# A change to a kernel

A Trainium2 kernel in Tile. Each change is traced through the code before it is run; then its result is given, and at the end why.

## The inputs

From the reference program:

~~~python
D_MODEL = 1024
BATCH = 1
SEQ = 2048
DEPTH = 1
N_META = 16
BLOCK = 128
PAD = BLOCK - N_META
HEAD_DIM = 64
SB_HEADS = 8
SB_WIDTH = SB_HEADS * HEAD_DIM
SWA_Q_HEADS = 16
SWA_KV_HEADS = 2
SWA_GROUP = SWA_Q_HEADS // SWA_KV_HEADS
SWA_WIDTH = SWA_Q_HEADS * HEAD_DIM
SWA_KV_WIDTH = SWA_KV_HEADS * HEAD_DIM
WINDOW = 128
ROPE_THETA = 10000.0
RMS_EPS = 1e-6
SPLITS = (SB_WIDTH, SB_WIDTH, SB_WIDTH, SWA_WIDTH, SWA_KV_WIDTH, SWA_KV_WIDTH, SB_WIDTH, SWA_WIDTH, D_MODEL, D_MODEL)
IN_COLS = sum(SPLITS)
kernel_name = "hybrid_stickbreak_swa_sink_gated"
_drawn_inputs = setup_inputs
def setup_inputs(seed: int = 0) -> dict:
    key = jax.random.key(seed)
    ks = jax.random.split(key, 10)
    f32 = jnp.float32
    x = jax.random.normal(ks[0], (BATCH, SEQ, D_MODEL), f32)
    meta_tokens = jax.random.normal(ks[1], (N_META, D_MODEL), f32)
    norm_gain = 1.0 + 0.02 * jax.random.normal(ks[2], (DEPTH, D_MODEL), f32)
    w_in = jax.random.normal(ks[3], (DEPTH, D_MODEL, IN_COLS), f32) * D_MODEL ** -0.5
    w_branch_sb = jax.random.normal(ks[4], (DEPTH, SB_WIDTH, D_MODEL), f32) * SB_WIDTH ** -0.5
    w_branch_swa = jax.random.normal(ks[5], (DEPTH, SWA_WIDTH, D_MODEL), f32) * SWA_WIDTH ** -0.5
    w_out = jax.random.normal(ks[6], (DEPTH, D_MODEL, D_MODEL), f32) * D_MODEL ** -0.5
    attn_sinks = jax.random.normal(ks[7], (DEPTH, SWA_Q_HEADS), f32)
    final_norm_gain = 1.0 + 0.02 * jax.random.normal(ks[8], (D_MODEL,), f32)
    return {"x": x, "meta_tokens": meta_tokens, "norm_gain": norm_gain, "w_in": w_in,
            "w_branch_sb": w_branch_sb, "w_branch_swa": w_branch_swa, "w_out": w_out,
            "attn_sinks": attn_sinks, "final_norm_gain": final_norm_gain}
def setup_inputs(seed=0):
    import zlib
    import numpy as np
    out = dict(_drawn_inputs(seed))
    spreads = {}
    factors = {'meta_tokens': 4.942, 'norm_gain': 8.0, 'attn_sinks': 8.0, 'final_norm_gain': 3.0}
    for name, (base, spread) in spreads.items():
        noise = np.random.default_rng([zlib.crc32(name.encode()), seed]).standard_normal(out[name].shape)
        drawn = base * np.exp(spread * noise) if base else spread * noise
        out[name] = __import__('jax').numpy.asarray(drawn.astype(out[name].dtype))
    for name, factor in factors.items():
        out[name] = (out[name] * factor).astype(out[name].dtype)
    return out
~~~

## The kernel

This version passes the check below. Parts that the changes do not touch are left out, as marked.

~~~python
from contextlib import ExitStack
import concourse.bass as bass
import concourse.tile as tile
from concourse import mybir
from concourse._compat import with_exitstack
F32 = mybir.dt.float32
F32R = mybir.dt.float32r
I32 = mybir.dt.int32
BF16 = mybir.dt.bfloat16
AF = mybir.ActivationFunctionType
ALU = mybir.AluOpType
AX = mybir.AxisListType
PSUM = bass.MemoryType.PSUM
DRAM = bass.MemoryType.DRAM
P = 128
D = 1024
KT = D // P
SEQ = 2048
NM = 16
GT = 512
RW = GT + NM
NB = SEQ // P
EPS = 1e-6
LT = 5
REST = ((11, 14), (16, 18))
PLAIN = 18
XS = 4
QB = 4
MID = 3
XP = (3, 7)
HS = True
SR = (1.05, 1.09)
ULAG = 3
AB = 6
QW = 6.0
C_SBQ, C_SBK, C_SBV, C_SWQ, C_SWK, C_SWV, C_SBZ, C_SWZ, C_GSB, C_GSW = (
    0, 512, 1024, 1536, 2560, 2688, 2816, 3328, 4352, 5376)
def f32(ap):
    return ap.bitcast(F32)
@with_exitstack
def tile_kernel(ctx, tc, x, xt, meta, metat, gain, w_in, w_sb, w_sw, w_out, sinks, fgain,
                cost, sint, ident_c, sel_c, out):
    nc = tc.nc
    V, A, G, T = nc.vector, nc.scalar, nc.gpsimd, nc.tensor
    def DMA(dst, src):
        nc.sync.dma_start(*(t.bitcast(F32) if t.dtype == F32R else t for t in (dst, src)))
    ctx.enter_context(tc.manual_schedule(engines={mybir.EngineType.PE}))
    cp = ctx.enter_context(tc.tile_pool(name="const", bufs=1, side="left"))
    dp = ctx.enter_context(tc.tile_pool(name="dram", bufs=1, space=DRAM))
    pp = ctx.enter_context(tc.tile_pool(name="ps", bufs=1, space=PSUM))
    def ps(tag):
        return pp.tile([P, 512], F32, tag=tag, name="ps_" + tag, bufs={"g": 2, "z": 2, "zm": 1, "t": 2, "o": 1}[tag])
    A.preload_act_table_set("natural_log_exp_and_others")
    ident = cp.tile([P, P], F32, name="ident")
    gn = cp.tile([P, KT], F32, name="gn")
    sel = cp.tile([P, 2, P], I32, name="sel")
    skb = cp.tile([P, 16], F32, name="skb")
    def late_consts():
        for i in range(2):
            DMA(sel[:, i, :], sel_c)
        DMA(skb, sinks.to_broadcast([P, 16]))
    vm = cp.tile([P, 4, P], F32R, name="vm")
    wm = [cp.tile([P, GT], F32R, name=f"wm{i}") for i in range(2)]
    vn = cp.tile([P, 4], F32, name="vn")
    vf = cp.tile([P, 16], F32, name="vf")
    mx = cp.tile([P, KT, 48], F32R, name="mx")
    mcs = cp.tile([P, 40], F32, name="mcs")
    for t in (vm, mx):
        V.memset(f32(t), 0.0)
    def dram(name, shape, dt=F32):
        return dp.tile(shape, dt, tag=name, name=name)
# ... lines 72 to 84 left out
    def split(h, l, src):
        if hsplit[0]:
            A.copy(h, src)
        else:
            G.tensor_scalar(h, src, 1.0, 1.0, op0=ALU.mult, op1=ALU.mult)
        (V if vsplit[0] else G).tensor_tensor(l, src, f32(h), op=ALU.subtract)
    def evac_split(h, l, acc, scale=1.0):
        A.activation(h, acc, AF.Copy, scale=scale)
        V.scalar_tensor_tensor(l, acc, scale, f32(h), op0=ALU.mult, op1=ALU.subtract)
    def rsqrt(r, ssq, pool, mid=lambda: None, t=None):
        V.tensor_scalar(ssq, ssq, 1.0 / D, EPS, op0=ALU.mult, op1=ALU.add)
        A.activation(r, ssq, AF.Ln)
        A.activation(r, r, AF.Exp, scale=-0.5)
        mid()
        if t is None:
            t = pool.tile([P, 4], F32, tag="nwt", name="nwt", bufs=2)[:r.shape[0], :r.shape[1]]
        V.tensor_tensor(t, r, r, op=ALU.mult)
        V.tensor_tensor(t, t, ssq, op=ALU.mult)
        V.tensor_scalar(t, t, -0.5, 1.5, op0=ALU.mult, op1=ALU.add)
        V.tensor_tensor(r, r, t, op=ALU.mult)
# ... lines 105 to 119 left out
    def chain(*gens):
        for g in gens:
            yield from g
    def drain(*gens):
        for _ in chain(*gens):
            pass
    wp = ctx.enter_context(tc.tile_pool(name="w", bufs=1, side="right"))
    kept = {}
    put_off, ready = [], {}
    def load(c0, w=w_in):
        raw = wp.tile([P, KT, P], F32, tag="raw", name="raw", bufs=2)[:, :w.shape[2], :]
        DMA(raw, w[c0 // P])
        return raw
    def weights(c0, w=w_in, raw=None, split=split):
# ... lines 134 to 136 left out
        wh, wl = (wp.tile([P, KT, P], F32R, tag=t, name=t, bufs=3)[:, :n, :] for t in ("wh", "wl"))
# ... lines 138 to 142 left out
        raw = load(c0, w) if raw is None else raw
# ... lines 144 to 152 left out
    def rings():
        lp = cst.enter_context(tc.tile_pool(name="cl", bufs=1, side="left"))
        return lambda dt=F32R: lp.tile([P, GT], dt, tag="L", name="ringl", bufs=32)
# ... lines 156 to 172 left out
    def finish(ringl, osw, first):
        cp = cst.enter_context(tc.tile_pool(name="wb", bufs=1, side="right"))
        banks = iter(range(1 << 30))
        def bank():
            return ps("gzt"[next(banks) % 3])
        def ringr(n, dt=F32R):
            return cp.tile([P, GT], dt, tag=f"R{n}", name="ringr", bufs=16)
        def small(tag, bufs):
            return cp.tile([P, GT], F32, tag=tag, name=tag, bufs=bufs)
        fg = cp.tile([P, D], F32, name="fg")
        DMA(fg, fgain.to_broadcast([P, D]))
        small("gt", 3), ringr(0), ringr(1)
        cp.tile([P, 48], F32, name="padr")
        def project(acc, ws, ox):
            nk = len(ox)
            for k in range(nk):
                (wh, wl), (h, l) = ws, ox[k]
                T.matmul(acc, lhsT=wh[:, k, :], rhs=h, start=k == 0, stop=False)
                T.matmul(acc, lhsT=wh[:, k, :], rhs=l, start=False, stop=False)
                T.matmul(acc, lhsT=wl[:, k, :], rhs=h, start=False, stop=k == nk - 1)
        for half, groups in enumerate(halves):
            part, merged, wo = {}, {}, {}
            def out_weights(k, ch):
                raw = small("a", AB)
                DMA(raw, w_out[0, k * P:(k + 1) * P, ch * GT:(ch + 1) * GT])
                h, l = wo[k, ch] = ringr(ch), ringr(ch)
                A.copy(h, raw)
                V.tensor_tensor(l, raw, f32(h), op=ALU.subtract)
# ... lines 201 to 228 left out
            for g in groups:
                for ts_ in ((0, 1, 2), (3,)) if g == groups[0] else ((0, 1), (2, 3)):
                    res, ssq = {}, {}
                    end = (half, g, ts_[-1]) == (1, groups[1], 3)
                    for ch in range(2):
                        cs = slice(ch * GT, (ch + 1) * GT)
                        for t in ts_:
                            row = g * GT + t * P
                            if ch == 0:
                                res[t] = cp.tile([P, D], F32, tag="xr", name="res", bufs=3)
# ... lines 239 to 248 left out
                            sq = cp.tile([P, GT], mybir.dt.bfloat16, tag="a", name="sq", bufs=AB)
                            if ch == 0:
                                ssq[t] = cp.tile([P, 2], F32, tag="ssq", name="ssq2", bufs=4)
# ... lines 252 to 255 left out
                            if end and t == 3:
                                V.tensor_tensor(r, r, fg[:, cs], op=ALU.mult)
                                if ch == 0:
                                    s0 = cp.tile([P, 1], F32, tag="rs", name="rs2", bufs=4)
                                    V.tensor_scalar(s0, ssq[t][:, 0:1], 1.0 / D, EPS, op0=ALU.mult, op1=ALU.add)
                    for t in ts_:
                        row = g * GT + t * P
                        if end and t == 3:
                            s1 = ssq[t][:, 1:2]
                            rs, u = (cp.tile([P, 1], F32, tag="rs", name="rs2", bufs=4) for _ in range(2))
# ... lines 266 to 278 left out
                        rs = cp.tile([P, 1], F32, tag="rs", name="rs2", bufs=4)
# ... lines 280 to 289 left out
    xp = fst.enter_context(tc.tile_pool(name="x", bufs=1, side="right"))
    tp = fst.enter_context(tc.tile_pool(name="tmp", bufs=1, side="right"))
    xh, xl = {}, {}
    def tmp(dt=F32, rows=P):
        return tp.tile([rows, GT], dt, tag="tmp", name="tmp", bufs=7)
    def ring_x(dt=F32):
        return tp.tile([P, GT], dt, tag="xs", name="xs", bufs=XS)
    def sums():
        return tp.tile([P, 2, 4], F32, tag="ssq", name="ssq", bufs=3)
    def squares(src, rows, n):
        ssq = sums()
        for i in range(n):
            for f in range(2):
                t = ring_x()
                DMA(t[:rows], src[i * rows:(i + 1) * rows, f * GT:(f + 1) * GT])
                A.activation(t[:rows], t[:rows], AF.Square, accum_out=ssq[:rows, f, i:i + 1])
        return ssq
    def scales(ssq, rows, n, tag="rs", mid=lambda: None):
        V.tensor_tensor(ssq[:rows, 0, :n], ssq[:rows, 0, :n], ssq[:rows, 1, :n], op=ALU.add)
        rs = tp.tile([P, 4], F32, tag=tag, name="rs", bufs=2)
        rsqrt(rs[:rows, :n], ssq[:rows, 0, :n], tp, mid)
        return rs
    def spread(rs, rows, n):
        acc = ps("t")
        for i in range(n):
            T.transpose(acc[:, i * rows:(i + 1) * rows], rs[:rows, i:i + 1].to_broadcast([rows, P]), ident[:rows, :rows])
        return acc[:, :n * rows]
    def scale_rows(rs, rb=None):
        if rb is None:
            rb = tp.tile([P, GT], F32, tag="rb", name="rb", bufs=1)
        A.copy(rb, spread(rs, P, 4))
        return rb
    def x_tiles(key, n):
        xh[key] = xp.tile([P, KT, GT], F32R, tag=f"xh{n}", name="xh")
        xl[key] = xp.tile([P, KT, GT], F32R, tag=f"xl{n}", name="xl")
    def normal(g, k, t, rb):
        V.scalar_tensor_tensor(t, t, gn[:, k:k + 1], rb, op0=ALU.mult, op1=ALU.mult)
        A.copy(xh[g][:, k, :], t)
        yield
        V.tensor_tensor(xl[g][:, k, :], t, f32(xh[g][:, k, :]), op=ALU.subtract)
    def prep(g, rs, rb=None):
        x_tiles(g, g % 2)
        if rb is None:
            rb = scale_rows(rs)
        for k in range(KT):
            t = ring_x()
            DMA(t, xt[g, k])
            drain(normal(g, k, t, rb))
    def prep_meta(rs):
        t = ring_x()[:, :KT * NM].rearrange("p (k t) -> p k t", k=KT)
        DMA(t, metat.rearrange("(k p) t -> p k t", p=P))
        rows = spread(rs, NM, 1)
        V.tensor_tensor(t, t, gn.unsqueeze(2).to_broadcast([P, KT, NM]), op=ALU.mult)
        V.tensor_tensor(t, t, rows.unsqueeze(1).to_broadcast([P, KT, NM]), op=ALU.mult)
        yield
        A.copy(mx[:, :, 0:NM], t)
        V.tensor_tensor(mx[:, :, 32:], t, f32(mx[:, :, 0:NM]), op=ALU.subtract)
    def gemm(acc, w, g, pm=None):
        wh, wl = w
        for k in range(KT):
            T.matmul(acc, lhsT=wh[:, k, :], rhs=xh[g][:, k, :], start=k == 0, stop=False)
            T.matmul(acc, lhsT=wh[:, k, :], rhs=xl[g][:, k, :], start=False, stop=False)
            T.matmul(acc, lhsT=wl[:, k, :], rhs=xh[g][:, k, :], start=False, stop=k == KT - 1)
            if k < KT - 1 or pm is not None:
                yield 0.65
        if pm is not None:
            gemm_meta(pm, w)
    def gemm_meta(pm, w):
        for k in range(KT):
            for t in w:
                T.matmul(pm[:48, :P], lhsT=mx[:, k, :], rhs=t[:, k, :], start=k == 0 and t is w[0],
                         stop=k == KT - 1 and t is w[1])
    def meta_sum(pm):
        t = tp.tile([NM, P], F32, tag="ms", name="ms", bufs=2)
        A.copy(t, pm[32:48, :P])
        V.tensor_tensor(t, pm[0:NM, :P], t, op=ALU.add)
        return t
    def meta_cols(ms, bank="zm"):
        tr = ps(bank)
        T.transpose(tr[:, :NM], ms, ident[:NM, :NM])
        return tr[:, :NM]
    def col_tile(w, g, use, first=False, bank="g", mbank="zm"):
        acc = ps(bank)
        pm = ps(mbank) if first else None
        yield from gemm(acc, w, g, pm)
        use(g, acc, None if pm is None else meta_sum(pm))
        yield 0.65
    spare = [False]
    held_ms = {}
    def load_held():
        for p in range(2):
            held_ms[p] = tp.tile([NM, P], F32, tag="msh", name="msh", bufs=2)
            DMA(held_ms[p], msd[p])
        pending.extend(held)
    def low(acc):
        return acc.bitcast(F32R) if spare[0] else tmp(F32R)
    def sb_k(p):
        def use(g, acc, ms):
            h, l = tmp(F32R), low(acc)
            evac_split(h, l, acc)
            for i, t in enumerate((h, l)):
                DMA(kd[p][g][i][:, :GT], t)
            if ms is not None:
                def later():
                    mc = meta_cols(held_ms[p] if p < 2 else ms, "t" if p < 2 else "zm")
                    h, l = tmp(F32R)[:, :NM], tmp(F32R)[:, :NM]
                    A.copy(h, mc)
                    V.tensor_tensor(l, mc, f32(h), op=ALU.subtract)
                    for i, t in enumerate((h, l)):
                        DMA(kd[p][3][i][:, GT:], t)
                pending.append(later)
        return weights(C_SBK + p * P), use, True
    def sb_q(p):
        def use(g, acc, ms):
            h, l = tmp(F32R), low(acc)
            evac_split(h, l, acc, 0.125)
            DMA(qd[p][g][0], h)
            DMA(qd[p][g][1], l)
        return weights(C_SBQ + p * P), use, False
    def to_rows(acc, hv, lv):
        t = tmp()
        A.copy(t, acc)
        def later():
            tr = ps("zm")
            for i in range(4):
                T.transpose(tr[:, i * P:(i + 1) * P], t[:, i * P:(i + 1) * P], ident)
            evac_split(hv, lv, tr.rearrange("p (b a d) -> p b a d", b=4, a=2))
        return later
    def meta_rows(ms, hv, lv):
        mv = ms.rearrange("p (a d) -> p a d", a=2)
        A.copy(hv, mv)
        V.tensor_tensor(lv, mv, f32(hv), op=ALU.subtract)
    pending, soon, late = [], [], []
    def flush(queue):
        todo = queue[:]
        del queue[:]
        for f in todo:
            f()
    def flush_all():
        while soon or late or pending:
            for queue in (soon, late, pending):
                flush(queue)
    def sb_v(p):
        def use(g, acc, ms):
            t, d = tmp(), tmp()
            A.copy(t, acc)
            V.tensor_tensor(d[:, :GT - 1], t[:, 1:], acc[:, :GT - 1], op=ALU.subtract)
            f0 = p % 2 * 8
            A.copy(vf[:, f0 + g % 2 * 4:f0 + g % 2 * 4 + 4], t.rearrange("p (b q) -> p b q", b=4)[:, :, 0])
            def join(nxt):
                V.tensor_tensor(d[:, GT - 1:], nxt, t[:, GT - 1:], op=ALU.subtract)
                if g % 2 == 0:
                    A.copy(vn[:, p:p + 1], t[:, 0:1])
            def rows():
                tr = ps("zm")
                for i in range(4):
                    T.transpose(tr[:, i * P:(i + 1) * P], d[:, i * P:(i + 1) * P], ident)
                if g < 2:
                    vt = wp.tile([P, 4, 2, P], F32R, tag="raw", name="vt", bufs=2)
                else:
                    vt = tp.tile([P, 4, 2, P], F32R, tag="vt", name="vt", bufs=1)
                evac_split(vt[:, :, :, 0:64], vt[:, :, :, 64:128], tr.rearrange("p (b a d) -> p b a d", b=4, a=2))
                DMA(vd[p][g].rearrange("a p b d -> p b a d"), vt)
            def firsts():
                tr = ps("t")
                T.transpose(tr[:8, :P], vf[:, f0:f0 + 8], ident)
                vb = tmp(F32R)
                for i, t in enumerate((vb[:8, :P], vb[:8, P:2 * P])):
                    if i == 0:
                        A.copy(t, tr[:8, :P])
                    else:
                        V.tensor_tensor(t, tr[:8, :P], f32(vb[:8, :P]), op=ALU.subtract)
                    DMA(vm[96 + 8 * i:104 + 8 * i, p], t)
            def meta():
                mc = meta_cols(ms)
                m = tmp()
                mv, md = m[:, :NM + 1], m[:, 32:64]
                G.memset(m[:, NM:64], 0.0)
                A.copy(mv[:, :NM], mc)
                for a in range(2):
                    r = slice(64 * a, 64 * a + 64)
                    V.tensor_tensor(md[r, NM * a:NM * (a + 1)], mv[r, 1:], mv[r, :NM], op=ALU.subtract)
                join(mv[:, 0:1])
                def turned():
                    tr = ps("t")
                    T.transpose(tr[:32, :P], md, ident)
                    A.copy(vm[0:32, p], tr[:32, :P])
                    V.tensor_tensor(vm[64:96, p], tr[:32, :P], f32(vm[0:32, p]), op=ALU.subtract)
                    A.copy(vm[32:64, p], f32(vm[0:32, p]))
                    rows()
                soon.append(turned)
            if ms is None:
                join(vn[:, p:p + 1] if g % 2 else vf[:, f0 + 4:f0 + 5])
            pending.append(rows if ms is None else meta)
            if g % 2 == 0:
                pending.append(lambda: late.append(firsts))
        return weights(C_SBV + p * P), use, "back"
    def gate(c0, dst, silu):
        def use(g, acc, ms):
            e = tmp()
            A.activation(e, acc, AF.Sigmoid)
            if silu:
                V.tensor_tensor(e, acc, e, op=ALU.mult)
            DMA(dst[g], e)
        return weights(c0), use, False
    def sums_of_x(bp, groups):
        g, g2 = groups
        b = {"11": (g, 0), "12": (g2, 0), "21": (g, KT // 2), "22": (g2, KT // 2)}
        q = {n: [t[i][:, k:k + KT // 2, :] for t in (xh, xl)] for n, (i, k) in b.items()}
        for t in ("s4h", "s4l"):
            bp.tile([P, KT // 2, P], F32R, tag=t, name=t, bufs=2)
        for n in ("t4", "t1", "t3", "t2"):
            q[n] = [bp.tile([P, KT // 2, GT], F32R, tag=n + e, name=n + e) for e in "hl"]
        def whole(n, k):
            t = tmp()
            V.tensor_tensor(t, f32(q[n][0][:, k, :]), f32(q[n][1][:, k, :]), op=ALU.add)
            return t
        def parted(n, k, t):
            h, l = (u[:, k, :] for u in q[n])
            A.copy(h, t)
            V.tensor_tensor(l, t, f32(h), op=ALU.subtract)
        ks = range(KT // 2)
        held = [], []
        for k in ks:
            b11, b12, b22 = (whole(n, k) for n in ("11", "12", "22"))
            t3, t1 = ring_x(), ps(("t", "t", "o", "zm")[k])
            V.tensor_tensor(t3, b22, b12, op=ALU.subtract)
            V.tensor_tensor(b22, t3, b11, op=ALU.add)
            parted("t2", k, b22)
            V.tensor_tensor(t1, b12, b11, op=ALU.subtract)
            held[0].append(t1)
            held[1].append(t3)
        yield q
        for n, ts in zip(("t1", "t3"), held):
            for k in ks:
                parted(n, k, ts[k])
        for k in ks:
            b21, (t2h, t2l) = whole("21", k), (f32(t[:, k, :]) for t in q["t2"])
            V.tensor_tensor(b21, b21, t2h, op=ALU.subtract)
            V.tensor_tensor(b21, b21, t2l, op=ALU.subtract)
            parted("t4", k, b21)
        yield q
    def pair_weights(bp, ca, cb, plain, first):
        t1, t3, t2 = ([wp.tile([P, KT, P], F32R, tag=t, name=t, bufs=3) for t in ("wh", "wl")] for _ in range(3))
        t4 = [bp.tile([P, KT // 2, P], F32R, tag=t, name=t, bufs=2) for t in ("s4h", "s4l")]
        lo, hi = slice(0, KT // 2), slice(KT // 2, KT)
        key = w_in.name, ca, cb
        if key in kept:
            for ts, ks in zip((t1, t3, t2, t4), kept[key]):
                for t, k in zip(ts, ks):
                    DMA(t, k)
        else:
            a, b = load(ca), load(cb)
            s = tp.tile([P, KT, P], F32, tag="vt", name="s", bufs=1)
            def parts(hl, t):
                A.copy(hl[0], t)
                V.tensor_tensor(hl[1], t, f32(hl[0]), op=ALU.subtract)
            parts(t1, a)
            V.tensor_tensor(s[:, hi], a[:, lo], b[:, lo], op=ALU.subtract)
            V.tensor_tensor(s[:, lo], b[:, hi], s[:, hi], op=ALU.subtract)
            parts(t3, s)
            V.tensor_tensor(a[:, lo], a[:, lo], s[:, lo], op=ALU.add)
            V.tensor_tensor(a[:, hi], a[:, hi], s[:, lo], op=ALU.subtract)
            parts(t2, a)
            parts(t4, b[:, hi])
            if plain:
                t5 = [(ring_x if first else tmp)(F32R).rearrange("p (k c) -> p k c", k=KT // 2) for _ in range(2)]
                parts(t5, b[:, lo])
                for c in (ca, cb):
                    kept[w_in.name, c] = [dram(f"{e}_{w_in.name}_{c}", [P, KT, P], F32R) for e in "hl"]
                for k, t in zip(kept[w_in.name, ca], t1):
                    DMA(k, t)
                for k, t, u in zip(kept[w_in.name, cb], t5, t4):
                    DMA(k[:, lo], t)
                    DMA(k[:, hi], u)
            else:
                kept[key] = []
                for n, ts in enumerate((t1, t3, t2, t4)):
                    kept[key].append([dram(f"p{n}{e}_{ca}", list(t.shape), F32R) for e, t in zip("hl", ts)])
                    for k, t in zip(kept[key][n], ts):
                        DMA(k, t)
        w = {"22": t4}
        for (n, n2), t in ((("11", "12"), t1), (("s2", "s3"), t3), (("s1", "s4"), t2)):
            w[n], w[n2] = ([u[:, c] for u in t] for c in (lo, hi))
        return w
    def seven(w, b, tag, use, lead):
        def product(acc, n, m, first, last):
            (wh, wl), (bh, bl) = w[n], b[m]
            for k in range(KT // 2):
                for i, (l, r) in enumerate(((wh, bh), (wh, bl), (wl, bh))):
                    T.matmul(acc, lhsT=l[:, k, :], rhs=r[:, k, :], start=first and k == i == 0,
                             stop=k == KT // 2 - 1 and i == 2, skip_group_check=not (first and last))
        a0, p1 = ps("g"), tmp()
        product(a0, "11", "11", True, lead)
        A.copy(p1, a0)
        if lead:
            a3 = ps(tag)
            product(a3, "12", "21", True, True)
            t = tmp()
            V.tensor_tensor(t, a3, p1, op=ALU.add)
            use(0, 0, t)
        yield
        a1, a2 = ps("z"), ps("t")
        u2, u3 = tmp(), tmp()
        product(a1, "s2", "t2", True, False)
        V.tensor_tensor(u2, a1, p1, op=ALU.add)
        if not lead:
            product(a0, "12", "21", False, True)
            use(0, 0, a0)
        a3 = ps(tag)
        product(a2, "s1", "t1", True, False)
        product(a1, "s3", "t3", False, True)
        V.tensor_tensor(u3, a1, p1, op=ALU.add)
        product(a3, "22", "t4", True, True)
        V.tensor_tensor(p1, a2, u3, op=ALU.add)
        V.tensor_tensor(u3, a3, u3, op=ALU.add)
        use(1, 1, p1)
        use(1, 0, u3)
        yield
        product(a2, "s4", "22", False, True)
        V.tensor_tensor(u2, a2, u2, op=ALU.add)
        use(0, 1, u2)
    def gate_pair(bp, ga, gb, groups, q, tag, plain, lead):
        tiles = ga, gb
        def use(m, n, t):
            c0, dst, silu, src = tiles[m]
            e = tmp()
            A.activation(e, t, AF.Sigmoid)
            if silu:
                V.tensor_tensor(e, t, e, op=ALU.mult)
            o = ring_x()
            DMA(o, src[groups[n]])
            V.tensor_tensor(e, e, o, op=ALU.mult)
            DMA(dst[groups[n]], e)
        w = pair_weights(bp, ga[0], gb[0], plain, lead)
        yield
        yield from seven(w, q, tag, use, lead)
    def in_line(pairs):
        for n, g in enumerate(pairs):
            if n == 0:
                next(g)
                yield n
                next(g)
            next(g)
            if n + 1 < len(pairs):
                next(pairs[n + 1])
                next(pairs[n + 1])
            drain(g)
            yield n
    def tiles_by_tile(makes, groups, meta=False):
        for mk in makes:
            w, use, wants = mk()
            for n, g in enumerate(reversed(groups) if wants == "back" else groups):
                yield from lagged(col_tile(w, g, use, meta and wants and n == 0))
    def by_group(ts, groups):
        for g in groups:
            for w, use, _ in ts:
                yield from lagged(col_tile(w, g, use))
    def lagged(gen):
        for n, c in enumerate(gen):
            yield c
            if n in (2, 4, 6):
                flush({2: soon, 4: late, 6: pending}[n])
    waiting = []
    def then(f):
        if hold[0]:
            waiting.append(f)
        else:
            f()
    hold = [False]
    def window(half, groups, sp):
        kk = sp.tile([P, 4, 9 * P], F32R, name="kk")
        vv = sp.tile([P, 9, 2, P], F32R, name="vv")
        ct = sp.tile([P, 2 * GT], F32, name="ct")
        sn = sp.tile([P, 2 * GT], F32, name="sn")
        DMA(ct, cost[:, groups[0] * GT:(groups[0] + 2) * GT])
        DMA(sn, sint[:, groups[0] * GT:(groups[0] + 2) * GT])
        sp.tile([P, 2, GT], F32R, tag="q", name="q", bufs=QB)
        for t in ("ph", "pl", "ch", "cl"):
            sp.tile([P, 4, P], F32R, tag=t, name=t, bufs=1)
        sp.tile([P, 2, GT], F32, tag="os", name="os", bufs=1)
        if half == 0:
            cm, sm = mcs[:, 0:NM], mcs[:, NM:2 * NM]
            DMA(cm, cost[:, SEQ:])
# ... lines 674 to 679 left out
        def rope(acc, c, s, t, u, scale):
            for o in range(0, P, 64):
                A.activation(u[o:o + 32], acc[o + 32:o + 64], AF.Copy, scale=scale)
                A.activation(u[o + 32:o + 64], acc[o:o + 32], AF.Copy, scale=scale)
            V.scalar_tensor_tensor(t, acc, scale, c, op0=ALU.mult, op1=ALU.mult)
            V.tensor_tensor(u, u, s, op=ALU.mult)
            V.tensor_tensor(t, t, u, op=ALU.add)
        def put_k(t, c0, n):
            cs = slice(c0, c0 + n)
            for a in range(2):
                r = slice(64 * a, 64 * a + 64)
                o = slice(64 - 64 * a, 128 - 64 * a)
                for d in (r, o):
                    A.copy(kk[d, 2 * a, cs], t[r])
                for d in (r, o):
                    V.tensor_tensor(kk[d, 2 * a + 1, cs], t[r], f32(kk[r, 2 * a, cs]), op=ALU.subtract)
        def cols(n):
            return slice(n * GT, (n + 1) * GT)
        def sw_k():
            def use(g, acc, ms):
                n = g - groups[0]
                t = tmp()
                rope(acc, ct[:, cols(n)], sn[:, cols(n)], t, tmp(), 1.0)
                then(lambda: put_k(t, n * GT, GT))
                if ms is not None:
                    def later():
                        t, u = (tmp()[:, :NM] for _ in range(2))
                        rope(meta_cols(ms, "t"), cm, sm, t, u, 1.0)
                        put_k(t, 8 * P, NM)
                    pending.append(later)
            return weights(C_SWK), use, True
        def sw_v():
            def use(g, acc, ms):
                n = g - groups[0]
                rows = to_rows(acc, vv[:, 4 * n:4 * n + 4, :, 0:64], vv[:, 4 * n:4 * n + 4, :, 64:128])
                def later():
                    rows()
                    if ms is not None:
                        meta_rows(ms, vv[:NM, 8, :, 0:64], vv[:NM, 8, :, 64:128])
                    if half == 0 and n == 0:
                        DMA(ksv, kk[:, :, 0:P])
                        DMA(vsv, vv[:, 0].rearrange("p a d -> p (a d)"))
                pending.append(later)
            return weights(C_SWV), use, True
        qs = {}
        def sw_q(p):
            def use(g, acc, ms):
                n = g - groups[0]
                t = tmp()
                rope(acc, ct[:, cols(n)], sn[:, cols(n)], t, tmp(), 0.125)
                q = sp.tile([P, 2, GT], F32R, tag="q", name="q", bufs=QB)
                def put_q():
                    for a in range(2):
                        r = slice(64 * a, 64 * a + 64)
                        o = slice(64 - 64 * a, 128 - 64 * a)
                        A.copy(q[r, a, :], t[r])
                        V.tensor_tensor(q[o, a, :], t[r], f32(q[r, a, :]), op=ALU.subtract)
                then(put_q)
                qs[p, g] = q, clock[0] + QW
            return weights(C_SWQ + p * P), use, False
        def scores(s, g, i, st):
            kv = s // 2
            blk = 4 * (g - groups[0]) + i
            sc = sp.tile([P, 4, P + 1], F32, tag="sc", name="sc", bufs=4)
# ... lines 744 to 758 left out
            nm, den = (sp.tile([P, 4], F32, tag=t, name=t, bufs=2) for t in ("nm", "den"))
# ... lines 760 to 766 left out
        def differences(b):
            w = tmp().rearrange("p (b a d) -> p b a d", b=2, a=2)
            V.tensor_tensor(w, f32(vv[:, b:b + 2]), f32(vv[:, b + 1:b + 3]), op=ALU.subtract)
            t = tmp()[:, :2 * P].rearrange("p (b a d) -> p b a d", b=2, a=2)
            V.tensor_tensor(t, w[:, :, :, 0:64], w[:, :, :, 64:], op=ALU.add)
            d = ring_x(F32R).rearrange("p (b a d) -> p b a d", b=2, a=2)
            A.copy(d[:, :, :, 0:64], t)
            V.tensor_tensor(d[:, :, :, 64:], t, f32(d[:, :, :, 0:64]), op=ALU.subtract)
            dv.extend([d[:, 0], d[:, 1]])
        def turn(s, g, i, st):
            tr = ps("t")
            for hh in range(4):
                T.transpose(tr[:, hh * P:(hh + 1) * P], st["sc"][:, hh, :P], ident)
            ph, pl, ch, cl = (sp.tile([P, 4, P], F32R, tag=t, name=t, bufs=1) for t in ("ph", "pl", "ch", "cl"))
            evac_split(ph, pl, tr.rearrange("p (a k) -> p a k", a=4))
            for full, cur in ((ph, ch), (pl, cl)):
                G.affine_select(out=cur, in_=f32(full), pattern=[[0, 4], [-1, P]],
                                compare_op=ALU.is_ge, fill=0.0, base=0, channel_multiplier=1)
            st["p"] = (ph, pl, ch, cl)
        def values(s, g, i, st):
            kv = s // 2
            blk = 4 * (g - groups[0]) + i
            if i == 0:
                os_[0] = sp.tile([P, 2, GT], F32, tag="os", name="os", bufs=1)
# ... lines 791 to 807 left out
        def attend():
            units = [(s, g, i, {}) for s in range(4) for g in groups for i in range(4)]
            n = len(units)
            for u in range(n + ULAG):
                if u >= ULAG:
                    turn(*units[u - ULAG])
                yield 1.25
                if u < n:
                    last = 2 * units[u][0] + 1, units[u][1]
                    while last not in qs or (clock[0] < qs[last][1] and not ending):
                        yield 0
                    scores(*units[u])
                    if u < 4:
                        differences(2 * u)
                    yield 0.9
                if u >= ULAG:
                    values(*units[u - ULAG])
        return sw_k, sw_v, sw_q, attend, ending
    def stick(groups, bp, squared=()):
        kt, vc = {}, {}
        rows_of = {}
        mask, xq = [], []
        bp.tile([P, 4, P], F32R, tag="v", name="vc", bufs=5)
        for t, name, n in (("q1", "q1", 2), ("q2", "q2", 2), ("wh", "wth", 3), ("wl", "wtl", 3)):
            bp.tile([P, GT], F32R, tag=t, name=name, bufs=n)
# ... lines 833 to 839 left out
        def load_kv(h, g):
            p, a = divmod(h, 2)
            r = slice(64 * a, 64 * a + 64)
            if h not in kt:
                if h == 1:
                    bp.tile([P, 40], F32, name="pad")
                kt[h] = bp.tile([P, (4 - groups[0]) * GT + NM], F32R, tag=f"k{h % 2}", name="kt", bufs=1)
            for c in range(g, 4):
                if (h, c) in vc:
                    continue
                c0 = (c - groups[0]) * GT
                cs = slice(c0, c0 + GT + (NM if c == 3 else 0))
                DMA(kt[h][0:64, cs], kd[p][c][0][r])
                DMA(kt[h][64:128, cs], kd[p][c][1][r])
                v = vc[h, c] = bp.tile([P, 4, P], F32R, tag="v", name="vc", bufs=5)
                DMA(v, vd[p][c][a])
        def load_q(h, g):
            p, a = divmod(h, 2)
            r = slice(64 * a, 64 * a + 64)
            q1 = bp.tile([P, GT], F32R, tag="q1", name="q1", bufs=2)
            q2 = bp.tile([P, GT], F32R, tag="q2", name="q2", bufs=2)
            for t in range(2):
                DMA(q1[64 * t:64 * t + 64], qd[p][g][t][r])
                DMA(q2[64 * t:64 * t + 64], qd[p][g][1 - t][r])
            return q1, q2
        state = {}
        pairs = {}
        def pair(h, g):
            if (h // 2, g) not in pairs:
                pairs[h // 2, g] = ring_x()[:, :P].rearrange("p (j a m) -> p j a m", j=4, a=2), ring_x()
            return pairs[h // 2, g]
        def row(h, g, n, j):
            if n == j == 0:
                load_kv(h, g)
                state[h, g] = {"q": load_q(h, g), "last": {}}
                n1 = len(state) - 1
                for t, acc in xq:
                    A.activation(t, t, AF.Square, accum_out=acc)
                del xq[:]
                if n1 > 5:
                    for src, acc in squared[2 * n1 - 12:2 * n1 - 10]:
                        t = bp.tile([P, GT], F32, tag="xq", name="xq", bufs=4)
                        DMA(t, src)
                        xq.append((t, acc))
            st = state[h, g]
            last = st["last"]
            b0 = 4 * (g + n) + j
            nb = min(4, NB - b0)
            end = b0 + nb == NB
            w = nb * P + (NM if end and nb < 4 else 0)
            k0 = (b0 - 4 * groups[0]) * P
            own = end and nb == 4
            z = ps("z")
            zm = ps("zm") if own else None
            parts = [(z, 0, w // 2), (zm, w // 2, w + NM)] if own else [(z, 0, w)]
            w = parts[-1][2]
            for t, qt in enumerate(st["q"]):
                lq = qt[:, j * P:(j + 1) * P]
                for acc, a, b in parts:
                    T.matmul(acc[:, :b - a], lhsT=lq, rhs=kt[h][:, k0 + a:k0 + b], start=t == 0, stop=t == 1)
            r = bp.tile([P, RW], F32, tag="row", name="row", bufs=12)
            for acc, a, b in parts:
                A.activation(r[:, a:b], acc[:, :b - a], AF.Sigmoid, scale=-1.0)
            if not mask:
                mask.append(bp.tile([P, RW], BF16, name="mask"))
                G.memset(mask[0], 0.0)
                G.affine_select(out=mask[0][:, :P], in_=mask[0][:, :P], pattern=[[1, P]], compare_op=ALU.is_ge,
                                fill=1.0, base=-1, channel_multiplier=-1)
            if n == 0:
                V.tensor_tensor_scan(r[:, :w], r[:, :w], mask[0][:, :w], 1.0, op0=ALU.mult, op1=ALU.max)
            else:
                V.tensor_tensor_scan(r[:, :w], r[:, :w], r[:, :w], last[j], op0=ALU.mult, op1=ALU.min)
            last[j] = r[:, w - 1:w]
            rows_of[h, g, n, j] = r
            if end:
                G.tensor_copy(pair(h, g)[0][:, j, h % 2], r[:, w - NM:w])
        def turn(h, g, n, i):
            i = 3 - i if n == 0 else i
            nr = i + 1 if n == 0 else 4
            tr = ps("t")
            for j in range(nr):
                k0 = (i - j) % 4 * P
                T.transpose(tr[:, j * P:(j + 1) * P], rows_of[h, g, n - (j > i), j][:, k0:k0 + P], ident)
            m = nr * P
            wh = bp.tile([P, GT], F32R, tag="wh", name="wth", bufs=3)
            wl = bp.tile([P, GT], F32R, tag="wl", name="wtl", bufs=3)
            evac_split(wh[:, :m], wl[:, :m], tr[:, :m])
            av_todo.append((h, g, vc[h, g + n][:, i, :], wh[:, :m], wl[:, :m], n == 0 and i == 3, i == (0 if g == 3 else 3) and g + n == 3))
        def turn_meta(h, g):
            tr = ps("t")
            for j in range(4):
                T.transpose(tr[:32, j * P:(j + 1) * P], pair(h, g)[0][:, j].rearrange("p a m -> p (a m)"), ident)
            w = wm[g % 2]
            evac_split(w[0:32], w[32:64], tr[:32])
            A.copy(w[64:96], f32(w[0:32]))
            av_todo.append((h, g, vm[:, h // 2, :], w, None, False, False))
        def values():
            h, g, v, wh, wl, first, last = av_todo.pop(0)
            st = state[h, g]
            if first:
                st["o"] = ps("o")
            o = st["o"]
# ... lines 942 to 948 left out
            for r in (wh, wl):
                T.matmul(o[:, :n], lhsT=v, rhs=r, start=first and r is wh, stop=last and r is wl)
            if last:
                p, a = divmod(h, 2)
                t, both = tmp(), pair(h, g)[1]
# ... lines 954 to 959 left out
        steps = [(h, g, n, j) for h in range(8) for g in reversed(groups) for n in range(4 - g) for j in range(4)]
        n = len(steps)
        turned = []
        for s in range(n + LT + 3):
            if s < n:
                row(*steps[s])
                yield 0.45 if s > LT else 1.0
            t = s - LT
            if 0 <= t < n:
# ... lines 969 to 980 left out
    plain = ([(C_GSB + p * P, gs[p], False, None) for p in range(8)] + [(C_GSW + p * P, gw[p], False, None) for p in range(8)])
# ... lines 982 to 987 left out
    hand.enter_context(tc.manual_schedule(engines={mybir.EngineType.DVE}))
    with (tc.tile_pool(name="start", bufs=1, side="left") as bp,
# ... lines 990 to 992 left out
        def unscaled(g, k, t):
            DMA(t, xt[g, k])
            uh, ul = xh["u", g][:, k, :], xl["u", g][:, k, :]
            A.activation(uh, t, AF.Copy, scale=gn[:, k:k + 1])
            V.scalar_tensor_tensor(ul, t, gn[:, k:k + 1], f32(uh), op0=ALU.mult, op1=ALU.subtract)
        def wide(g, i):
            t = bp.tile([P, D], F32, tag="row0", name="row0", bufs=3)
            DMA(t, x[g * GT + i * P:g * GT + (i + 1) * P, :])
            return t
        def square(t, ssq, i, f=0):
            A.activation(t, t, AF.Square, accum_out=ssq[:, f, i:i + 1])
        def products(g, n, tag):
            accs[g, n] = ps(tag)
            drain(gemm(accs[g, n], ts[n][0], ("u", g)))
        def meta_product(n):
            pm = ps("zm")
            gemm_meta(pm, ts[n][0])
            ms[n] = meta_sum(pm)
        def scaled(g, n, rb):
            t = tmp()
            V.tensor_tensor(t, accs[g, n], rb, op=ALU.mult)
            return t
        def in_turns(*gens):
            live = list(gens)
            while live:
                live = [i for i in live if next(i, i) is not i]
# ... lines 1019 to 1022 left out
        def by_halves(wh, wl, raw):
            a, b = slice(0, KT // 2), slice(KT // 2, KT)
            A.copy(wh[:, a], raw[:, a])
            V.tensor_tensor(wl[:, a], raw[:, a], f32(wh[:, a]), op=ALU.subtract)
            def rest():
                A.copy(wh[:, b], raw[:, b])
                G.tensor_tensor(wl[:, b], raw[:, b], f32(wh[:, b]), op=ALU.subtract)
            second.append(rest)
        raw = load(C_SBK)
# ... lines 1032 to 1035 left out
        for k in range(KT):
            raws.append(bp.tile([P, GT], F32, tag="raw0", name="raw0", bufs=KT))
# ... lines 1038 to 1048 left out
        def blocks(g):
            r = slice(g * GT + 3 * P, (g + 1) * GT)
            ts = [(wide(g, i), i, 0) for i in range(3)] + [(ring_x(), 3, f) for f in range(2)]
            for t, i, f in ts[3:]:
                DMA(t, x[r, f * GT:(f + 1) * GT])
            return ts
# ... lines 1055 to 1059 left out
        xh["u", g1] = bp.tile([P, KT, GT], F32R, tag="uh", name="uh")
        xl["u", g1] = bp.tile([P, KT, GT], F32R, tag="ul", name="ul")
        for k in range(KT):
            unscaled(g1, k, bp.tile([P, GT], F32, tag="raw1", name="raw1", bufs=4) if k < 4 else tmp())
        rb0 = scale_rows(rs, bp.tile([P, GT], F32, tag="rb0", name="rb0"))
# ... lines 1065 to 1074 left out
        def last_weights(n):
            c = (C_SWK, C_SWV)[n]
            ready[c] = weights(c, raw=raw2[n])
# ... lines 1078 to 1099 left out
        raw = load(C_SWQ)
        pair = wp.tile([P, KT, P], F32, tag="raw", name="raw", bufs=2).rearrange("p k c -> p (k c)")
# ... lines 1102 to 1124 left out
    put_off = None
    held = pending[:]
    del pending[:]
    for half, groups in enumerate(halves):
        gts = gts_of[half]
        with tc.tile_pool(name=f"swa{half}", bufs=1, side="left") as sp:
            m = half == 0
            vsplit[0] = True
            if not m:
                ts = [mk() for mk in sbt[:3]]
                rs = rs1
            if not m:
                prep(groups[1], rs)
                A.activation(tp.tile([P, 4], F32, tag="nwt", name="nwt", bufs=2)[:, :1], xl[groups[1]][:, 0, 0:1], AF.Exp, scale=0.0)
                drain(by_group(ts, groups[:1]), by_group(ts, groups[1:]))
            if m:
                late_consts()
            sw_k, sw_v, sw_q, attend, ending = window(half, groups, sp)
            q = [[lambda p=p: sw_q(p) for p in (2 * s, 2 * s + 1)] for s in range(4)]
            steps = [(s, g) for s in range(4) for g in groups]
            if m:
# ... lines 1146 to 1158 left out
                late.extend(meta_k)
                pending.append(load_held)
            else:
                drain(tiles_by_tile([sw_k, sw_v], groups), tiles_by_tile(q[0], groups[:1]))
# ... lines 1163 to 1165 left out
            side = attend()
            weave(main, side, 4 * 2.15 / 20.8 * SR[half])
            ending.append(1)
            drain(side)
            flush_all()
        with tc.tile_pool(name=f"sb{half}", bufs=1, side="left") as bp:
            hsplit[0] = vsplit[0] = True
            next_sums = {g: sums() for g in halves[1]} if half == 0 else {}
            side = stick(groups, bp, [(x[g * GT + i * P:g * GT + (i + 1) * P, f * GT:(f + 1) * GT], ssq[:, f, i:i + 1])
                                      for g, ssq in next_sums.items() for i in range(4) for f in range(2)])
            ahead = 3 - half
            drain(tiles_by_tile(gts[1:ahead], groups))
            rest, pairs0 = REST[half]
            cost_sb = 8 * sum(4 * (4 - g) for g in groups) * 1.31 + 8 * 0.75
            ratio = cost_sb / ((rest - ahead) * 10.4)
            weave(tiles_by_tile(gts[ahead:rest], groups), side, ratio)
            drain(side)
        with tc.tile_pool(name=f"pairs{half}", bufs=1, side="left") as bp:
            ts = [mk() for mk in gts[rest:pairs0]]
            sums_q = sums_of_x(bp, groups)
            tq = next(sums_q)
            for n, (w, use, _) in enumerate(ts):
                for i, g in enumerate(groups):
                    drain(lagged(col_tile(w, g, use, bank="gz"[i])))
            order = gss[half]
            todo = in_line([gate_pair(bp, order[n], order[n + 1], groups, tq, ("o", "zm")[n // 2 % 2],
                                      half == 0 and n < PLAIN, n == pairs0) for n in range(pairs0, 26, 2)])
            next(todo)
            next(sums_q)
            for n in todo:
                if half == 0 and n == 4:
# ... lines 1197 to 1199 left out
                    rs = tp.tile([P, 8], F32, tag="rs8", name="rs", bufs=1)
                    rsqrt(rs, t, tp, t=u)
                    rs0, rs1 = rs[:, :4], rs[:, 4:]
        if half == 0:
            rb = scale_rows(rs0)
            ts = [mk() for mk in gts[26:]]
# ... lines 1206 to 1208 left out
        else:
# ... lines 1210 to 1212 left out
            for mk in gts[26:]:
                if mk is gts[-1]:
                    with tc.manual_schedule(engines={mybir.EngineType.Activation}):
                        drain(tiles_by_tile([mk], groups))
                        A.preload_act_table_set("natural_log_exp_and_others")
# ... lines 1218 to 1221 left out
            osw.update(gated(zw, None, todo, ringl, tmp))
    first = weights(0, w_sw)
    fst.close()
    finish(ringl, osw, first)
    cst.close()
_OUT = (2048, 1024)
def kernel(**inputs):
    import numpy as np
    import concourse.bacc as bacc
    from concourse.bass_utils import run_bass_kernel_spmd
    a = {k: np.asarray(v) for k, v in inputs.items()}
    half = 32
    inv = np.power(10000.0, (-np.arange(half, dtype=np.float32) / np.float32(half)).astype(np.float64)).astype(np.float32)
    pos = np.arange(SEQ + NM - 1, -1, -1, dtype=np.float32)
    ang = (pos[None, :] * inv[:, None]).astype(np.float64)
    sin = np.sin(ang).astype(np.float32)
    q = np.arange(P)
    def col_tiles(w):
        return w.reshape(w.shape[0] // P, P, w.shape[1] // P, P).transpose(2, 1, 0, 3)
    arrays = {
# ... lines 1242 to 1252 left out
        "cost": np.tile(np.cos(ang).astype(np.float32), (4, 1)),
        "sint": np.tile(np.concatenate([-sin, sin]), (2, 1)),
# ... lines 1255 to 1259 left out
    args = [nc.dram_tensor(f"in_{k}", v.shape, mybir.dt.from_np(v.dtype), kind="ExternalInput").ap()
            for k, v in arrays.items()]
    args.append(nc.dram_tensor("out_0", _OUT, F32, kind="ExternalOutput").ap())
# ... lines 1263 to 1267 left out
~~~

## The check

Each version is built for the chip and then run in the instruction-level simulator with its race detector on. The run must end, and the outputs must be finite and agree with the reference within bounds. A version can fail by a data race, a semaphore race, a deadlock, NaN or inf, wrong values, a read of memory that it has not written, or a refusal by the build. The simulator fills memory that was never written with NaN and refuses most reads of bytes that still belong to an earlier tile. Tile gives a tile its slot at its first write; tiles of one tag take their slots in the order in which the code first writes them, while other ready work may be reordered; a deadlock over slots is found when the kernel is built. The race detector takes semaphore waits and drains, with what follows from them, as order. Queue order serves between TensorE's matmuls and transposes, except in the row-tile case below; on another engine it does not order a compute instruction's write after an earlier compute instruction's read, whatever the distance. It also counts as data races, when nothing orders them, two engines on one PSUM bank and 32-partition quadrant, reads included; two matmuls from different row tiles of one tiling mode into one bank and quadrant; and two Pool instructions in which different Q7 cores both read or both write the same 16 partitions, the cores being counted from each operand's start partition. A wait on an engine's compute instruction covers its earlier compute instructions. Most reads of SBUF or PSUM bytes last written under another tensor's name are refused, padding included.

## Change 1, to the kernel above

~~~diff
--- before.py
+++ after.py
@@ -527,9 +527,12 @@
             b21, (t2h, t2l) = whole("21", k), (f32(t[:, k, :]) for t in q["t2"])
             V.tensor_tensor(b21, b21, t2h, op=ALU.subtract)
             V.tensor_tensor(b21, b21, t2l, op=ALU.subtract)
-            parted("t4", k, b21)
+            held[0].append(b21)
         yield q
-    def pair_weights(bp, ca, cb, plain, first):
+        for k, t in zip(ks, held[0][KT // 2:]):
+            parted("t4", k, t)
+        yield q
+    def pair_weights(bp, ca, cb, plain):
         t1, t3, t2 = ([wp.tile([P, KT, P], F32R, tag=t, name=t, bufs=3) for t in ("wh", "wl")] for _ in range(3))
         t4 = [bp.tile([P, KT // 2, P], F32R, tag=t, name=t, bufs=2) for t in ("s4h", "s4l")]
         lo, hi = slice(0, KT // 2), slice(KT // 2, KT)
@@ -553,7 +556,7 @@
             parts(t2, a)
             parts(t4, b[:, hi])
             if plain:
-                t5 = [(ring_x if first else tmp)(F32R).rearrange("p (k c) -> p k c", k=KT // 2) for _ in range(2)]
+                t5 = [ring_x(F32R).rearrange("p (k c) -> p k c", k=KT // 2) for _ in range(2)]
                 parts(t5, b[:, lo])
                 for c in (ca, cb):
                     kept[w_in.name, c] = [dram(f"{e}_{w_in.name}_{c}", [P, KT, P], F32R) for e in "hl"]
@@ -572,7 +575,7 @@
         for (n, n2), t in ((("11", "12"), t1), (("s2", "s3"), t3), (("s1", "s4"), t2)):
             w[n], w[n2] = ([u[:, c] for u in t] for c in (lo, hi))
         return w
-    def seven(w, b, tag, use, lead):
+    def seven(w, b, tag, use, lead, between):
         def product(acc, n, m, first, last):
             (wh, wl), (bh, bl) = w[n], b[m]
             for k in range(KT // 2):
@@ -587,13 +590,16 @@
             product(a3, "12", "21", True, True)
             t = tmp()
             V.tensor_tensor(t, a3, p1, op=ALU.add)
-            use(0, 0, t)
         yield
         a1, a2 = ps("z"), ps("t")
         u2, u3 = tmp(), tmp()
         product(a1, "s2", "t2", True, False)
         V.tensor_tensor(u2, a1, p1, op=ALU.add)
-        if not lead:
+        if lead:
+            between()
+            use(0, 0, t)
+            yield
+        else:
             product(a0, "12", "21", False, True)
             use(0, 0, a0)
         a3 = ps(tag)
@@ -609,7 +615,7 @@
         product(a2, "s4", "22", False, True)
         V.tensor_tensor(u2, a2, u2, op=ALU.add)
         use(0, 1, u2)
-    def gate_pair(bp, ga, gb, groups, q, tag, plain, lead):
+    def gate_pair(bp, ga, gb, groups, q, tag, plain, lead, between):
         tiles = ga, gb
         def use(m, n, t):
             c0, dst, silu, src = tiles[m]
@@ -621,18 +627,24 @@
             DMA(o, src[groups[n]])
             V.tensor_tensor(e, e, o, op=ALU.mult)
             DMA(dst[groups[n]], e)
-        w = pair_weights(bp, ga[0], gb[0], plain, lead)
+        w = pair_weights(bp, ga[0], gb[0], plain)
         yield
-        yield from seven(w, q, tag, use, lead)
+        yield from seven(w, q, tag, use, lead, between)
     def in_line(pairs):
         for n, g in enumerate(pairs):
             if n == 0:
                 next(g)
                 yield n
+                with tc.manual_schedule(engines={mybir.EngineType.DVE}):
+                    next(g)
+                    next(g)
+                    next(pairs[1])
+                    next(g)
+            else:
                 next(g)
-            next(g)
+                if n + 1 < len(pairs):
+                    next(pairs[n + 1])
             if n + 1 < len(pairs):
-                next(pairs[n + 1])
                 next(pairs[n + 1])
             drain(g)
             yield n
@@ -868,17 +880,19 @@
             if (h // 2, g) not in pairs:
                 pairs[h // 2, g] = ring_x()[:, :P].rearrange("p (j a m) -> p j a m", j=4, a=2), ring_x()
             return pairs[h // 2, g]
+        def row_tile():
+            return bp.tile([P, RW], F32, tag="row", name="row", bufs=15 if squared else 12)
         def row(h, g, n, j):
             if n == j == 0:
+                state[h, g] = {"q": load_q(h, g), "last": {}}
                 load_kv(h, g)
-                state[h, g] = {"q": load_q(h, g), "last": {}}
                 n1 = len(state) - 1
                 for t, acc in xq:
                     A.activation(t, t, AF.Square, accum_out=acc)
                 del xq[:]
                 if n1 > 5:
                     for src, acc in squared[2 * n1 - 12:2 * n1 - 10]:
-                        t = bp.tile([P, GT], F32, tag="xq", name="xq", bufs=4)
+                        t = row_tile()[:, :GT]
                         DMA(t, src)
                         xq.append((t, acc))
             st = state[h, g]
@@ -897,7 +911,7 @@
                 lq = qt[:, j * P:(j + 1) * P]
                 for acc, a, b in parts:
                     T.matmul(acc[:, :b - a], lhsT=lq, rhs=kt[h][:, k0 + a:k0 + b], start=t == 0, stop=t == 1)
-            r = bp.tile([P, RW], F32, tag="row", name="row", bufs=12)
+            r = row_tile()
             for acc, a, b in parts:
                 A.activation(r[:, a:b], acc[:, :b - a], AF.Sigmoid, scale=-1.0)
             if not mask:
@@ -1189,7 +1203,7 @@
                     drain(lagged(col_tile(w, g, use, bank="gz"[i])))
             order = gss[half]
             todo = in_line([gate_pair(bp, order[n], order[n + 1], groups, tq, ("o", "zm")[n // 2 % 2],
-                                      half == 0 and n < PLAIN, n == pairs0) for n in range(pairs0, 26, 2)])
+                                      half == 0 and n < PLAIN, n == pairs0, lambda: next(sums_q)) for n in range(pairs0, 26, 2)])
             next(todo)
             next(sums_q)
             for n in todo:
~~~

### Trace

1. The hunks, in order.
   - `sums_of_x`: the four `b21` tiles (tag "tmp", 7 slots) go into `held[0]`. The split into `t4` moves behind the second `yield q`, with a third yield after it.
   - `pair_weights`: the parameter `first` goes, and `t5` always comes from `ring_x` (tag "xs", 4 slots).
   - `seven`: gains `between`. For the lead pair, `between()` and `use(0, 0, t)` move after `u2`, and a yield is added.
   - `gate_pair`: passes `between` on.
   - `in_line`: for pair 0, four `next` calls run under `manual_schedule` of DVE, among them `next(pairs[1])`.
   - `stick`: the q load goes before the k/v load, tag "xq" goes, and its tiles come from tag "row" (15 slots if `squared`, else 12).
   - The call site gives `lambda: next(sums_q)`.

2. Indexing in `sums_of_x`. After the first loop `held[0]` holds four PSUM tiles t1 and `held[1]` four t3. The second section reads `ts[k]` for k = 0..3 before any append. Four `b21` are then appended, so `held[0][KT // 2:]` is entries 4..7, with KT // 2 = 4. `zip(ks, ...)` pairs k = 0..3 with them. The generator yields three times: at `tq = next(sums_q)`, at the `next(sums_q)` after `next(todo)`, and inside `between()`. Only the lead pair calls `between`, once per half, so there is no StopIteration.

3. Is `t4` written before it is read? Its reader is `product(a3, "22", "t4", True, True)`, which `seven` traces after the lead yield. `between()` is traced before that yield, so the write comes first in the trace and the dependency is a plain read after write.

4. Do four held `b21` overfill "tmp"? By first write the order is b21 ×4, p1, t, u2, which makes seven. u3 is named but not yet written. Then `between()` reads the four b21 and frees them, and `e` of `use(0, 0, t)` is the eighth first write. It waits for the copy and subtract of the first b21, which need only t4's own tile. Nothing in that chain needs `e`, so the count fits exactly.

5. Yield count of the lead generator: weights, the "11" part, the lead part, the part through `use(1, 0, u3)`, then the end. `in_line` takes one next before its own yield and three in the block, then `drain(g)`. That agrees. Pair 1 gets its first `next` (weights) inside the block and its second (product "11") after the block. For n ≥ 1 the sequence is the old one.

6. The DVE order is now fixed within the block. In code order for half 0 (pairs0 = 14, so pair 0 is n = 14 and pair 1 is n = 16):
   - pair 0: `t` = a3 + p1, then `u2` = a1 + p1;
   - `between`: four t4 subtracts;
   - `use(0, 0, t)`: its products;
   - pair 1's `pair_weights`: t1's subtract, the `s` arithmetic, `parts(t3, s)`, the `a` arithmetic, `parts(t2, a)`, `parts(t4, ...)`, `parts(t5, ...)`;
   - pair 0 again: `u3` = a1 + p1, `p1` = a2 + u3, `u3` = a3 + u3, and the products of `use(1, 1)` and `use(1, 0)`.

   In half 0 pair 1 takes the else branch, because `key = w_in.name, ca, cb` has not been stored. The vector arithmetic is therefore really emitted.

7. Slots of "wh" and "wl": each has `bufs=3`, and one `pair_weights` takes three of each. Pair 0 holds all three: t1 for "11" and "12", t3 for "s2" and "s3", t2 for "s1" and "s4", by `(("s1", "s4"), t2)`. Pair 1's three tiles are first written in the order t1, t3, t2. Each needs a slot that pair 0 gives back.

8. Can pair 1's t1 get its slot? Pair 0's "11" and lead "12" products are traced before, in the fixed PE order, and need no later vector instruction. It can.

9. Can pair 1's t3? It needs pair 0's `product(a1, "s3", "t3", False, True)`. On PE this follows `product(a2, "s1", "t1", True, False)`. It waits for `u2`'s read of a1, which is earlier in DVE order. t1, t3 and a2's bank come from earlier work too. It runs even while DVE stands at `parts(t3, s)`, so this one closes.

10. Can pair 1's t2? Pair 0's t1 and t3 slots have gone to pair 1's first two tiles, which are live until pair 1's own products. The only slot left is pair 0's t2, and that is free only after `product(a2, "s4", "22", False, True)`. That product adds into bank a2 after `V.tensor_tensor(p1, a2, u3, op=ALU.add)` must have read the partial sum, so it waits for that vector read. By step 6 that read, and the `u3` it takes, come after pair 1's `V.tensor_tensor(hl[1], t, f32(hl[0]), op=ALU.subtract)` for t2.
    - DVE: pair 1's t2 subtract waits for the slots of pair 0's t2, and for the copy into `hl[0]`, whose "wh" slot is held likewise.
    - PE: "s4" waits for `p1 = a2 + u3`.
    - DVE: `p1 = a2 + u3` stands behind the t2 subtract.

    This is a cycle.

11. Does anything break it? In the version before, DVE was free to issue `u3` and `p1` ahead of the weights, since ready work could be reordered; also `next(g)` through `use(1, 0, u3)` was traced before `next(pairs[1])`. The new block reverses that trace order and also forbids the reordering. For n ≥ 1 the old order stays. The scalar copy into "wh" waits for the same slot, so another engine gives no way round. The t2 tile cannot reach any of the three slots earlier, because pair 1's own t1 and t3 hold the other two.

12. In half 1 the kept path loads pair 1 by DMA, so the cycle concerns half 0 only; that half is built first.

13. `stick`: xq's 4 × 2048 B go and row gains 3 × 2112 B, so space shrinks. At most two squared tiles wait at a time, against three added row slots. `state` is set before `n1` is counted, as before. `load_q` reads nothing from `load_kv`. These places close. `t5` from `ring_x` in pair 1 takes slots whose readers are DMAs or earlier multiplies, and its subtract is reached only after the cycle anyway.

14. The indexing, the tmp count and the row slots hold. The certain fault is the three-slot weight ring against the fixed DVE order around `next(pairs[1])`. Pair 1's third weight pair waits for product "s4", "s4" waits for the read of a2, and that read is queued behind the weight. It does not depend on timing, so the build is forecast to report a slot deadlock before any run.

Verdict before the run: it deadlocks (chance of passing: 5 in 100).

### Result

The version deadlocked.

~~~text
DeadlockException: Deadlock detected!
Tile raw_7770 (needed by I-7771, InstDMACopy from kernel.py::46) is waiting for a slot of tag 'raw' (without tag= or offset=, a tile's tag is its name) of pool 'w' (bufs=2); all of that tag's slots are held by raw_7551, raw_7553.
Tile wh_7547 (needed by I-7564, InstTensorCopy from kernel.py::548) is waiting for a slot of tag 'wh' (without tag= or offset=, a tile's tag is its name) of pool 'w' (bufs=3); all of that tag's slots are held by wh_7412, wh_7543, wh_7545.
If the tiles on a line above must be live at the same time, raise bufs= for their tag or give some of them another tag.
  line 1277, in kernel: with tile.TileContext(nc, schedule_with_timeline_sim=True) as tc:
~~~

## Trying a fix

Step 10 found it: `wh_7547` is pair 1's third weight, `I-7564` its copy; `wh_7543` and `wh_7545` are its first two, `wh_7412` pair 0's t2; `raw_7551` and `raw_7553`, which block `raw_7770`, are pair 1's inputs. Pair 0's reads of a2 must precede pair 1's weights.

~~~diff
--- before.py
+++ after.py
@@ -639,6 +639,6 @@
                     next(g)
                     next(g)
+                    next(g)
                     next(pairs[1])
-                    next(g)
             else:
                 next(g)
~~~

Pair 0's `u3` and `p1` now precede pair 1's weights in the fixed DVE order, so "s4" can run and free the third slot. On PE, pair 1's "11" still precedes "s4", but needs only t1, whose subtract comes earlier. Slots of "tmp" fit: `e`, `u3` and two more `e` follow four freed `b21`. "xs" wraps onto multiplied `o` tiles. The risk left is the stick section, whose three added row slots cover two squared tiles. Chance of passing: 84 in 100.

The patched version passed the check.

The run confirms the reordering; the patched version was not run on a chip. The patch cures the fault for the check and keeps the DVE block, but gives up placing pair 1's t1 and t3 work before `u3`. The try's "Pair 0's reads of a2 must precede pair 1's weights" is too broad: only the first read, `V.tensor_tensor(p1, a2, u3, op=ALU.add)`, must come first, and only pair 1's t2 subtract must wait behind it. The second read of a2 follows "s4" and is still traced after pair 1's weights. No other printed place shows the slip.

## Why change 1 failed

The rule comes from the code: a ring slot is free only after its last reader, so inside `with tc.manual_schedule(engines={mybir.EngineType.DVE}):` that reader must not wait for vector work queued behind the tile that needs the slot. Before the change, the `next(g)` that emits `V.tensor_tensor(p1, a2, u3, op=ALU.add)` was traced before `next(pairs[n + 1])`, and this block did not exist.

On a chip. The build stops while the instructions are being ordered, so no program exists and nothing reaches a chip.

The trace in hindsight. Step 10 decided it, with the slot count of step 7 and the DVE order of step 6. Step 12 rests on `gss`, which is not printed, for half 1 meeting stored keys. Step 11's remark that DVE was free in the earlier version rests on the left-out closing of `hand`. The raw wait was not foreseen, but it likely follows from the same stall. Step 13 is loose in two places, without effect on the verdict: the space shrinks only in half 0, since `squared` is empty in half 1, and an "xs" slot that pair 1's `t5` takes may also have the earlier copy and subtract of a `t3` tile, or the subtract of pair 0's `t5`, among its readers. The patched version is consistent with steps 2, 4, 5 and 13: its `t4` split through `between`, its "tmp" use, its yield counts and its 15 "row" slots remain and pass, though no run tested them alone.

To carry over. When a change fixes one engine's order around an interleaved generator, check each ring tile written inside the block: the reader that frees its slot must not wait for an instruction that the fixed engine runs after one that waits for that slot, directly or through another engine's write.
